# A change to a kernel

A Trainium2 kernel in raw Bass. Each change is traced through the code before it is run; then its result is given, and at the end why.

## The inputs

From the reference program:

~~~python
D_MODEL = 1024
BATCH = 1
SEQ = 512
DEPTH = 1
N_BRANCH = 3
MIX_W = D_MODEL // 2
RWKV_HEAD = 64
RWKV_HEADS = MIX_W // RWKV_HEAD
RWKV_DECAY_RANK = 64
RWKV_A_RANK = 64
RWKV_G_RANK = 128
RWKV_GN_EPS = RWKV_HEAD * 1e-5
S5_GROUP = 16
S5_GROUPS = MIX_W // S5_GROUP
S5_STATE = 64
GLA_HEADS = 4
GLA_DV = MIX_W // GLA_HEADS
GLA_DK = GLA_DV // 2
GLA_GATE_RANK = 16
GLA_GATE_NORM = 16.0
GLA_CHUNK = 64
N_MEM = 256
XA_HEADS = 4
XA_HEAD = D_MODEL // XA_HEADS
D_FF = 2816
CONV_W = 3
NORM_EPS = 1e-6
RWKV_SIZES = (MIX_W, MIX_W, MIX_W, RWKV_DECAY_RANK, RWKV_A_RANK, RWKV_G_RANK)
RWKV_COLS = 3 * MIX_W + RWKV_DECAY_RANK + RWKV_A_RANK + RWKV_G_RANK
S5_COLS = MIX_W
GLA_SIZES = (GLA_HEADS * GLA_DK, GLA_HEADS * GLA_DK, MIX_W, GLA_GATE_RANK, MIX_W)
GLA_COLS = 2 * GLA_HEADS * GLA_DK + 2 * MIX_W + GLA_GATE_RANK
GATE_COLS = N_BRANCH * D_MODEL
IN_SIZES = (RWKV_COLS, S5_COLS, GLA_COLS, GATE_COLS)
N_IN = RWKV_COLS + S5_COLS + GLA_COLS + GATE_COLS
DEPTH_2 = 2
def setup_inputs(seed=0):
    out = dict(first_inputs(seed))
    for name, value in second_inputs(seed + 1).items():
        if name != "x":
            out[name + "_2"] = value
    return out
def setup_inputs(seed=0):
    import zlib
    import numpy as np
    out = dict(_drawn_inputs(seed))
    spreads = {}
    factors = {'rw_w_up': 3.807,
     'rw_a0': 4.933,
     'rw_k_k': 8.0,
     'rw_k_a': 8.0,
     'rw_ln_w': 8.0,
     'rw_ln_b': 8.0,
     's5_a_re': 64.0,
     's5_a_im': 40.856,
     's5_b_re': 58.808,
     's5_b_im': 57.624,
     's5_c_re': 58.96,
     's5_c_im': 57.256,
     's5_log_step': 42.312,
     's5_b_glu': 8.0,
     'gla_norm': 8.0,
     'norm_mem': 8.0,
     'norm_xattn': 8.0,
     'norm_ffn': 3.951,
     'ffn_conv_b': 3.916,
     'ctx_2': 4.053,
     'norm_mix_w_2': 3.673,
     'attn_q_norm_2': 8.0,
     'attn_k_norm_2': 8.0,
     'hgrn_out_norm_2': 6.91,
     'norm_ffn_w_2': 3.218}
    for name, (base, spread) in spreads.items():
        noise = np.random.default_rng([zlib.crc32(name.encode()), seed]).standard_normal(out[name].shape)
        drawn = base * np.exp(spread * noise) if base else spread * noise
        out[name] = __import__('jax').numpy.asarray(drawn.astype(out[name].dtype))
    for name, factor in factors.items():
        out[name] = (out[name] * factor).astype(out[name].dtype)
    return out
~~~

## The kernel

This version passes the check below. Parts that the changes do not touch are left out, as marked.

~~~python
import itertools
import math
from contextlib import ExitStack, contextmanager
import numpy as np
import concourse.bass as bass
from concourse import mybir
from concourse.alu_op_type import AluOpType as ALU
F32 = mybir.dt.float32
F32R = mybir.dt.float32r
ACT = mybir.ActivationFunctionType
AX = mybir.AxisListType
P = 128
# ... lines 13 to 15 left out
CTX = 256
T = CTX + L
HALF = T // 2
MEM = 256
# ... lines 20 to 25 left out
NORM_EPS = 1e-6
GN_EPS = 64 * 1e-5
C = 64
# ... lines 29 to 32 left out
ADA_TILES = 2 * 6 * DT
ADA_WIDE = 512
ADA_QUADS = ADA_TILES * P // (4 * ADA_WIDE)
# ... lines 36 to 69 left out
        self.sem, self.base = sem, 0
    def at(self, k):
        return self.base + k
# ... lines 73 to 76 left out
        self.eng, self.sem, self.n = eng, count.sem, count.base
    def tick(self):
        self.n += 1
        return 1
    def now(self):
        return self.n
class Kernel:
# ... lines 84 to 123 left out
    def sb(self, name, shape, ctx=None, dtype=F32):
        self.made[name] = self.made.get(name, 0) + 1
        if self.made[name] > 1:
            name += f"_{self.made[name]}"
        return (ctx or self.ctx).enter_context(self.nc.sbuf_tensor(name, shape, dtype))
# ... lines 129 to 134 left out
    def const(self, name, a=0, w=None):
        w = dict(CONSTS)[name] if w is None else w
        return self.K[:, CCOL[name] + a:CCOL[name] + a + w]
# ... lines 138 to 166 left out
def build(k):
# ... lines 168 to 170 left out
    k.X = k.sb("residual", [P, DT, T])
# ... lines 172 to 177 left out
    k.BANKS = k.ctx.enter_context(nc.psum_tensor("banks", [P, 8, 512], F32))
    k.PS = [k.BANKS[:, b, :] for b in range(8)]
# ... lines 180 to 196 left out
def store(k):
    stored, summed = k.count("output_stored"), k.count("squares_summed")
    rooted, made = k.count("result_rooted"), k.count("result_normed")
    with ExitStack() as s:
        RS = k.sb("result_root", [P, L], s)
# ... lines 202 to 224 left out
    def __init__(self, k, name, width, ctx, first=0, tiles=DT):
        self.first = first
        self.hi = k.sb(name + "_high", [P, tiles, width], ctx, F32R)
        self.lo = k.sb(name + "_low", [P, tiles, width], ctx, F32R)
    def at(self, t, cols, rows=slice(0, P)):
        c = slice(cols.start - self.first, cols.stop - self.first)
        return self.hi[rows, t, c], self.lo[rows, t, c]
# ... lines 232 to 246 left out
class Layer:
# ... lines 248 to 273 left out
    def bank(self, at_):
# ... lines 275 to 319 left out
        half = (self.a1 - self.a0) // 2
# ... lines 321 to 331 left out
    def __init__(self, name, src, width, bank, part=0, scale=None, wait=None, held=None):
        self.name, self.src, self.width, self.bank = name, src, width, bank
        self.part, self.scale, self.wait, self.held = part, scale, wait, held
# ... lines 335 to 341 left out
    def __init__(self, name, src, width, bank, gain, dst, shift=None, on="vector", part=0, eps=NORM_EPS,
                 behind=None, root=None, scaled=None, depth=3, rest=DT,
                 partner=None):
        self.depth, self.rest, self.partner = depth, rest, partner
        self.name, self.src, self.width, self.bank, self.gain, self.dst = name, src, width, bank, gain, dst
# ... lines 347 to 490 left out
def linear(k, section, parts, evac, kt=DT, tiles=4, on="vector", per=1, beside=None, more=None,
# ... lines 492 to 506 left out
    first = lay.n0 if split else k.made_high
# ... lines 508 to 758 left out
    e.eng.activation(out, mean, ACT.Ln, scale=scale, bias=eps[0:out.shape[0], :]).then_inc(e.sem, e.tick())
    e.eng.wait_ge(e.sem, e.now())
    e.eng.activation(out, out, ACT.Exp, scale=-0.5).then_inc(e.sem, e.tick())
# ... lines 762 to 764 left out
    X = k.X
# ... lines 766 to 823 left out
        ends.update(squared=DT, squares_added=1, squares_summed=1, prepared=1)
# ... lines 825 to 857 left out
def at(buf, t, a=None, b=None):
    a = 0 if a is None else a
    b = buf.shape[2] if b is None else b
    return buf[:, t, a:b]
# ... lines 862 to 883 left out
def merge_branch(k, b, parts, M, G, T1):
    kept, taken = k.emptied["scalar"], k.count("s5_gates_taken")
# ... lines 886 to 938 left out
    half, c = n // 2 % 2, (n % 2) * 4 * ADA_WIDE
# ... lines 940 to 1057 left out
def rwkv_chunks(k, PR, B, KK, LX, Y, CW):
# ... lines 1059 to 1080 left out
    with ExitStack() as s:
# ... lines 1082 to 1092 left out
        banks = k.PS
# ... lines 1094 to 1097 left out
        nothing = k.count("no_rows_cleared")
# ... lines 1099 to 1102 left out
        def half(b, h):
            return banks[b][:, h * NH * C:(h + 1) * NH * C].rearrange("p (i n) -> p i n", n=C)
        def tokens(i):
            return slice(i * C, i * C + C)
        with k.stage() as (block, ends):
# ... lines 1108 to 1119 left out
            def _(a):
# ... lines 1121 to 1124 left out
                def exponentials(i):
                    tk = tokens(i)
                    if i:
                        a.wait_ge(*product("tokens", i - 1))
                    if i >= 2:
                        a.wait_ge(*vector("z", i - 2))
                    a.activation(EN, PR[:, 12:16, tk], ACT.Exp, scale=-1.0).then_inc(e.sem, e.tick())
                    a.activation(EX[i % 2][:], LX[:, :, tk], ACT.Exp).then_inc(e.sem, e.tick())
                    a.activation(EL[i % 2][:], PR[:, 12:16, tk], ACT.Exp).then_inc(e.sem, e.tick())
                    a.activation(EE[i % 2][:], PR[:, 12:16, i * C + C - 1:i * C + C], ACT.Exp).then_inc(e.sem, e.tick())
                    give()
# ... lines 1136 to 1252 left out
            def _(v):
# ... lines 1254 to 1331 left out
                bias = k.vec("ada_b", 0, ADA_TILES).rearrange("p (q j h a) -> p h j q a", j=4, h=4, a=1)
                for h in range(4):
                    turned = banks[0][:, h * P:(h + 1) * P].rearrange("p (j r) -> p j r", j=4)[:, :, 0:2 * ADA_QUADS]
                    turned = turned.rearrange("p j (q a) -> p j q a", a=2)
# ... lines 1336 to 1411 left out
def s5(k, Y, G, WG):
    with ExitStack() as s:
# ... lines 1414 to 1416 left out
        S = k.sb("s5_gate", [P, MT, L], s)
        kept, gated, taken = k.emptied["scalar"], k.count("s5_gated"), k.count("s5_gates_taken")
# ... lines 1419 to 1442 left out
def s5_states(k, U, Y, G, WG, s):
# ... lines 1444 to 1448 left out
    SC = k.sb("s5_c", [P, 2, ST, 32], s)
    SBT = k.sb("s5_b_states", [P, 2, ST, 32], s)
    FB = k.sb("s5_b_stepped", [P, 2, 4, P], s)
    SCL = k.sb("s5_c_stepped", [P, 2, ST, 32], s)
# ... lines 1453 to 1462 left out
    S = k.sb("s5_states", [P, 2, 2, LC], s)
    X = Q[:].rearrange("p a b n -> p a (b n)")
# ... lines 1465 to 1468 left out
    forced, turned, summed = k.count("products_ready"), k.count("operands_ready"), k.count("exps_ready")
# ... lines 1470 to 1515 left out
    def by_scalar(e, n):
        a = e.eng
        if n == 0:
            a.activation(W["t0"][:], k.vec("s5_step", 0, ST), ACT.Exp).then_inc(e.sem, e.tick())
# ... lines 1520 to 1522 left out
            a.activation(W["mag"][:], W["mag"][:], ACT.Exp).then_inc(e.sem, e.tick())
# ... lines 1524 to 1535 left out
    def by_vector(e, n):
# ... lines 1537 to 1612 left out
        if n == 2:
# ... lines 1614 to 1623 left out
            sc, scl = (x[:].rearrange("p c t n -> p c (t n)") for x in (SC, SCL))
            re, im = (LB[:, c:c + 1].rearrange("p c t n -> p c (t n)").to_broadcast([P, 2, ST * 32]) for c in range(2))
            t(scl, sc, re, ALU.mult).then_inc(e.sem, e.tick())
            t(X, sc, im, ALU.mult).then_inc(e.sem, e.tick())
# ... lines 1628 to 1647 left out
    kept = k.emptied["scalar"]
# ... lines 1649 to 1654 left out
    with k.stage() as (block, ends):
# ... lines 1656 to 1659 left out
        def _(g):
            e = k.engine(g, "gpsimd_steps", ends)
            for i in range(2, ST):
                a = ANG[:, i % 2]
                g.wait_ge(turns.sem, turns.at(i - 1))
                g.wait_ge(turned.sem, turned.at(i - 1))
# ... lines 1666 to 1672 left out
        def _(a):
            e = k.engine(a, "scalar_steps", ends)
            def keep_gate(n):
# ... lines 1676 to 1678 left out
                a.sem_inc(kept.sem, 1)
            own[1].high(e)
            for i in range(1, ST):
                if i + 1 < ST:
                    turn(e, i + 1, turns)
                if i >= 2:
                    a.wait_ge(angles.sem, angles.at(i - 1))
                    a.wait_ge(turned.sem, turned.at(i - 1))
# ... lines 1687 to 1701 left out
        def _(pe):
# ... lines 1703 to 1711 left out
            def half_gate(n, x0):
                p = own[n]
                if x0 == 0:
                    if n >= 2:
                        pe.wait_ge(kept.sem, inputs_kept + n - 1)
# ... lines 1717 to 1729 left out
            pe.wait_ge(kept.sem, inputs_kept)
# ... lines 1731 to 1733 left out
            for i in range(ST):
# ... lines 1735 to 1737 left out
                pe.wait_ge(turned.sem, turned.at(i + 1))
# ... lines 1739 to 1755 left out
        def _(v):
# ... lines 1757 to 1766 left out
            for i in range(ST):
# ... lines 1768 to 1791 left out
                v.sem_inc(turned.sem, 1)
# ... lines 1793 to 1796 left out
        ends.update(turns_ready=ST - 2, angles_ready=ST - 2, tables_ready=ST - 1, drive_used=ST, products_ready=ST,
                    operands_ready=ST, exps_ready=ST, exps_used=MT)
    k.made_high = k.made_low = lay.n0 + DT
    lay.end()
def gla(k, Y, GKD, WG, G, M):
# ... lines 1802 to 1805 left out
    turned, masked = k.count("gla_tokens_kept"), k.count("gla_scores_masked")
    evicted = k.emptied["scalar"]
    with ExitStack() as s:
# ... lines 1809 to 1811 left out
        KS = k.sb("gla_k_scaled", [P, 2, 2, L], s)
        KI, KL = KS[:, 0], KS[:, 1]
# ... lines 1814 to 1830 left out
        def half(e):
            return slice(C * e, C * e + C)
        def chunks(x):
            return x.rearrange("p t (c n) -> p t c n", n=C)
        def by_scalar(e, n):
            a = e.eng
            if n == 2:
# ... lines 1838 to 1840 left out
                a.activation(KI, KI, ACT.Exp, scale=-1.0).then_inc(e.sem, e.tick())
                a.wait_ge(e.sem, e.now())
                a.activation(KI, KI, ACT.Ln, bias=k.eps[1.0][:]).then_inc(e.sem, e.tick())
                a.wait_ge(e.sem, e.now())
                a.sem_inc(logged.sem, 1)
            if n == 5:
                a.wait_ge(left.sem, left.at(1))
                a.activation(Q, GB[:], ACT.Exp).then_inc(e.sem, e.tick())
                a.activation(KI, GB[:], ACT.Exp, scale=-1.0).then_inc(e.sem, e.tick())
                a.wait_ge(e.sem, e.now())
                a.sem_inc(exps.sem, 1)
            if n == 6:
                a.activation(KL, KL, ACT.Exp).then_inc(e.sem, e.tick())
                a.activation(EE[:], last, ACT.Exp).then_inc(e.sem, e.tick())
# ... lines 1855 to 1865 left out
            if n == 11:
# ... lines 1867 to 1877 left out
                a.sem_inc(turned.sem, 1)
        def by_vector(e, n):
# ... lines 1880 to 1892 left out
            if n == 3:
# ... lines 1894 to 1896 left out
                for t in range(2):
                    v.tensor_tensor_scan(GB[:, t, :], k.const("reset", 0, L), KI[:, t, :], 0.0, ALU.mult, ALU.add).then_inc(e.sem, e.tick())
# ... lines 1899 to 1912 left out
            if n == 8:
                v.wait_ge(exps.sem, exps.at(2))
                v.tensor_tensor(KL, PG[:, 2:4, :], KL, ALU.mult).then_inc(e.sem, e.tick())
# ... lines 1916 to 1968 left out
def gla_outputs(k, KT, W, R, EE, SQ, PG, Y, parts):
    NCK = L // C
    turned, masked = k.count("gla_tokens_kept"), k.count("gla_scores_masked")
# ... lines 1972 to 1974 left out
    def half(e):
        return slice(C * e, C * e + C)
# ... lines 1977 to 1979 left out
    def by_tensor(pe, n):
        if n == 0:
            pe.wait_ge(turned.sem, 1)
# ... lines 1983 to 2028 left out
    def by_scalar(e, n):
# ... lines 2030 to 2034 left out
        if n == 5:
            a.wait_ge(summed.sem, 1)
            for h in range(4):
                a.activation(SQ[:, h, :], k.PS[4 + h], ACT.Ln, scale=1.0 / P, bias=k.eps[1e-5][:]).then_inc(e.sem, e.tick())
            a.wait_ge(e.sem, e.now())
            a.activation(SQ, SQ, ACT.Exp, scale=-0.5).then_inc(e.sem, e.tick())
# ... lines 2041 to 2047 left out
def cross_attention(k):
    X = k.X
    context_loaded = k.count("context_loaded")
    with ExitStack() as s0:
        H = Split(k, "normed", L, s0, first=CTX)
        with ExitStack() as s:
# ... lines 2054 to 2081 left out
            jobs = []
            for h in range(4):
                jobs.append(Job(q=[Q[:, 2 * h + d, :] for d in range(2)], k=[KT[:, 2 * h + d, :] for d in range(2)],
                                keys=MEM, queries=L,
# ... lines 2086 to 2095 left out
class Job:
    def __init__(self, q, k, keys, queries, v, out):
        self.q, self.k, self.keys, self.queries, self.v, self.out = q, k, keys, queries, v, out
def attention(k, jobs, scale):
    units = [(j, qt) for j, job in enumerate(jobs) for qt in range(job.queries // P)]
    last_of = {}
    for u, (j, qt) in enumerate(units):
        last_of[j] = u
    n_units = len(units)
    kmax = max(j.keys for j in jobs)
    qmax = max(j.queries for j in jobs)
    outs = [(j, o) for j, job in enumerate(jobs) for o in range(len(job.out))]
    first_out = {}
    for n, (j, o) in enumerate(outs):
        first_out.setdefault(j, n)
    scored, maxed, exped, normed, turned, kept_s, kept_v, made, taken = (k.count(x) for x in (
# ... lines 2112 to 2123 stand in the diff
            def _(pe):
# ... lines 2125 to 2154 stand in the diff
                            pe.wait_ge(taken.sem, taken.at(n - 1))
                        r = job.out[o]
                        base = r.partition_start
                        ps = k.PS[6 + n % 2][base:base + r.hi.shape[0], 0:job.queries]
                        for c in range(job.keys // P):
                            mm = pe.matmul(ps, job.v[o](c), PT[:, j % 2, c, 0:job.queries], start=(c == 0),
                                           stop=(c == job.keys // P - 1))
# ... lines 2162 to 2170 stand in the diff
                        turn(u)
            @block.vector
# ... lines 2173 to 2185 stand in the diff
                    v.sem_inc(maxed.sem, 1)
                def out(j):
                    job = jobs[j]
                    for o in range(len(job.out)):
                        n = first_out[j] + o
                        v.wait_ge(made.sem, made.at(n + 1))
                        r = job.out[o]
                        base = r.partition_start
                        ps = k.PS[6 + n % 2][base:base + r.hi.shape[0], 0:job.queries]
                        if n >= 2:
                            v.wait_ge(parted.sem, parted.at(n - 1))
                        v.tensor_copy(OS[base:base + r.hi.shape[0], n % 2, 0:job.queries], ps).then_inc(e.sem, e.tick())
# ... lines 2198 to 2205 stand in the diff
                    v.tensor_scalar(probs, probs, RS[:, x], None, ALU.mult).then_inc(normed.sem, 1)
# ... lines 2207 to 2224 stand in the diff
                ends["vector_steps"] = e.n - k.dve_steps.base
            @block.gpsimd
            def _(g):
                e = k.engine(g, "gpsimd_steps", ends)
                for n, (j, o) in enumerate(outs):
                    r = jobs[j].out[o]
                    base = r.partition_start
                    x = OS[base:base + r.hi.shape[0], n % 2, 0:jobs[j].queries]
# ... lines 2233 to 2235 left out
                    low_part(e, r.lo, x, r.hi)
                    g.wait_ge(e.sem, e.now())
                    g.sem_inc(parted.sem, 1)
                ends["gpsimd_steps"] = e.n - k.pool_steps.base
            @block.scalar
# ... lines 2241 to 2253 stand in the diff
                def keep(u):
                    j, qt = units[u]
# ... lines 2256 to 2274 stand in the diff
    squashed = k.count("squashed")
    with ExitStack() as s:
        U = Split(k, "ffn_hidden", L, s, first=CTX, tiles=FT)
        with ExitStack() as s1:
            H = Split(k, "normed", L, s1, first=CTX)
# ... lines 2280 to 2308 left out
        before = evicted.base - 2 * FT
# ... lines 2310 to 2322 left out
def second_block(k):
    s = k.arena2
    X = k.X
# ... lines 2326 to 2344 left out
    def swiglu_latent(up, down, layer):
        with ExitStack() as s1:
            U = Split(k, "ffn_hidden", L, s1, first=CTX, tiles=FT)
            with ExitStack() as s2:
                H = Split(k, "normed", L, s2, first=CTX)
# ... lines 2350 to 2371 left out
    def swiglu(H, layer, thirds):
        with ExitStack() as s1:
# ... lines 2374 to 2389 left out
            first = modulated(H.at, layer, 1, 1)
# ... lines 2391 to 2400 left out
    with ExitStack() as s1:
        H = Split(k, "normed", T, s1)
# ... lines 2403 to 2410 left out
    with ExitStack() as s1:
        OH = k.sb("hgrn_out", [P, DT, L], s1)
        with ExitStack() as s2:
            H = Split(k, "normed", T, s2)
# ... lines 2415 to 2421 left out
def gqa(k, H, lead):
    with ExitStack() as s:
        Q = k.sb("gq_queries", [P, DT, T], s)
        V = k.sb("gq_values", [P, T // P, 256], s)
        KH, KL = (k.sb("gq_keys_" + x, [P, 4, T], s, F32R) for x in ("high", "low"))
        s1 = s.enter_context(ExitStack())
        K = k.sb("gq_keys", [P, 2, T], s1)
        both = [H.operand(LAT), H.operand(CTX_)]
# ... lines 2430 to 2453 left out
def pair_attention(k, Q, KH, KL, V, H, scale):
    pairs = [(t, LAT, T) for t in range(DT)] + [(t, CTX_, CTX) for t in range(DT)]
    groups = [(j, qt) for j, (t, cols, keys) in enumerate(pairs) for qt in range((cols.stop - cols.start) // P)]
    units = [(g, p) for g in range(len(groups)) for p in range(2)]
    last_group = {}
    for g, (j, qt) in enumerate(groups):
        last_group[j] = g
    n_units, n_groups, n_pairs = len(units), len(groups), len(pairs)
    scored, maxed, exped, inverted, normed, turned, kept_s, kept_v, multiplied, high_taken, low_taken = (
        k.count(x) for x in ("scores_ready", "maximum_ready", "exps_ready", "sums_inverted", "probs_ready", "probs_turned",
                             "turned_kept_scalar", "turned_kept_vector", "group_multiplied",
                             "output_high_taken", "products_taken"))
    rounded, parted = k.count("queries_rounded"), k.count("queries_parted")
    with ExitStack() as s:
        QS = k.sb("pa_queries", [P, 2 * QUERIES_AHEAD, P], s, F32R)
        PB = k.sb("pa_probs", [P, 3, T], s)
        PT = k.sb("pa_turned", [P, 2, 2, T // P, P], s)
        MX, NM, SM, RS = (k.sb("pa_" + x, [P, 4], s) for x in ("max", "bias", "sum", "inverse"))
        flat = k.BANKS[:].rearrange("p b n -> p (b n)")
        def of(u):
            g, p = units[u]
            j, qt = groups[g]
            t, cols, keys = pairs[j]
            return g, p, j, qt, t, cols, keys
        def queries(u):
            g, p, j, qt, t, cols, keys = of(u)
            return Q[rows(p), t, cols.start + qt * P:cols.start + qt * P + P]
        def split_at(keys):
            n = keys // P
            return n, (n * 2 + 2) // 3 if n > 2 else 1
        def rows(p):
            return slice(64 * p, 64 * p + 64)
        with k.stage() as (block, ends):
            @block.tensor
            def _(pe):
                def score(u):
                    g, p, j, qt, t, cols, keys = of(u)
                    pe.wait_ge(parted.sem, parted.at(u + 1))
                    if u >= 2:
                        pe.wait_ge(exped.sem, exped.at(u - 1))
                    b, kv = 2 * (u % 2), 2 * (t // 4) + p
                    q = QS[:, u % (2 * QUERIES_AHEAD), :]
                    for c in range(0, keys, 512):
                        w = min(512, keys - c)
                        pe.matmul(k.PS[b + c // 512][:, 0:w], q, KH[:, kv, c:c + w], start=True, stop=False)
                        mm = pe.matmul(k.PS[b + c // 512][:, 0:w], q, KL[:, kv, c:c + w], start=False, stop=True)
                    mm.then_inc(scored.sem, 1)
                def turn(u):
                    keys = of(u)[6]
                    n, a = split_at(keys)
                    pe.wait_ge(normed.sem, normed.at(u + 1))
                    if u:
                        pe.wait_ge(kept_s.sem, kept_s.at(u))
                        pe.wait_ge(kept_v.sem, kept_v.at(u))
                    for c in range(n):
                        x = c if c < a else c - a
                        mm = pe.transpose(k.PS[4 + (c >= a)][:, x * P:x * P + P],
                                          PB[:, u % 3, c * P:c * P + P], k.const("ident"))
                    mm.then_inc(turned.sem, 1)
                def multiply(g):
                    j, qt = groups[g]
                    t, cols, keys = pairs[j]
                    pe.wait_ge(kept_s.sem, kept_s.at(2 * g + 2))
                    pe.wait_ge(kept_v.sem, kept_v.at(2 * g + 2))
                    if qt == 0 and j >= 2:
                        pe.wait_ge(high_taken.sem, high_taken.at(j - 1))
                        pe.wait_ge(low_taken.sem, low_taken.at(j - 1))
                    n = keys // P
                    for c in range(n):
                        for p in range(2):
                            kv = 2 * (t // 4) + p
                            mm = pe.matmul(k.PS[6 + j % 2][rows(p), qt * P:qt * P + P], V[:, c, 64 * kv:64 * kv + 64],
                                           PT[:, g % 2, p, c, :], start=(c == 0), stop=(c == n - 1))
                    mm.then_inc(multiplied.sem, 1)
                score(0)
                score(1)
                for u in range(n_units + 3):
                    if u + 2 < n_units:
                        score(u + 2)
                    if u % 2 == 1 and u >= 3 and (u - 3) // 2 < n_groups:
                        multiply((u - 3) // 2)
                    if u < n_units:
                        turn(u)
            @block.vector
            def _(v):
                e = k.engine(v, "vector_steps", ends)
                def maximum(u):
                    keys = of(u)[6]
                    b, x = 2 * (u % 2), slice(u % 4, u % 4 + 1)
                    v.wait_ge(scored.sem, scored.at(u + 1))
                    v.tensor_reduce(MX[:, x], flat[:, b * 512:b * 512 + keys], AX.X, ALU.max).then_inc(e.sem, e.tick())
                    v.wait_ge(e.sem, e.now())
                    v.tensor_scalar(NM[:, x], MX[:, x], -scale, None, ALU.mult).then_inc(maxed.sem, 1)
                def invert(u):
                    x = slice(u % 4, u % 4 + 1)
                    v.wait_ge(exped.sem, exped.at(u + 1))
                    v.reciprocal(RS[:, x], SM[:, x]).then_inc(inverted.sem, 1)
                def keep(u):
                    g, p, j, qt, t, cols, keys = of(u)
                    n, a = split_at(keys)
                    v.wait_ge(turned.sem, turned.at(u + 1))
                    if p == 0 and g >= 2:
                        v.wait_ge(multiplied.sem, multiplied.at(g - 1))
                    v.tensor_copy(PT[:, g % 2, p, a:n, :],
                                  k.PS[5][:, 0:(n - a) * P].rearrange("p (c n) -> p c n", n=P)).then_inc(kept_v.sem, 1)
                def low(j):
                    t, cols, keys = pairs[j]
                    hi, lo = H.at(t, cols)
                    v.wait_ge(high_taken.sem, high_taken.at(j + 1))
                    v.tensor_tensor(lo, k.PS[6 + j % 2][:, 0:cols.stop - cols.start], hi.bitcast(F32),
                                    ALU.subtract).then_inc(low_taken.sem, 1)
                maximum(0)
                for u in range(n_units + 6):
                    if u + 1 < n_units:
                        maximum(u + 1)
                    if u < n_units:
                        invert(u)
                    if 1 <= u <= n_units:
# ... lines 2572 to 2579 left out
            def _(g):
# ... lines 2581 to 2588 left out
                for u in range(n_units):
                    if u and u + QUERIES_AHEAD - 1 < n_units:
                        g.wait_ge(normed.sem, normed.at(u))
                        part(u + QUERIES_AHEAD - 1)
                    x = slice(u % 4, u % 4 + 1)
                    probs = PB[:, u % 3, 0:of(u)[6]]
                    g.wait_ge(inverted.sem, inverted.at(u + 1))
                    g.tensor_scalar(probs, probs, RS[:, x], 1.0, ALU.mult, ALU.mult).then_inc(normed.sem, 1)
            @block.scalar
            def _(a):
                e = k.engine(a, "scalar_steps", ends)
                def part(u):
                    p, x = units[u][1], u % (2 * QUERIES_AHEAD)
                    if u >= 2 * QUERIES_AHEAD:
                        a.wait_ge(scored.sem, scored.at(u - 2 * QUERIES_AHEAD + 1))
                    a.activation(QS[rows(p), x, :], queries(u), ACT.Copy).then_inc(rounded.sem, 1)
                def exponentials(u):
                    keys = of(u)[6]
                    b, x = 2 * (u % 2), slice(u % 4, u % 4 + 1)
                    a.wait_ge(maxed.sem, maxed.at(u + 1))
                    if u >= 3:
                        a.wait_ge(turned.sem, turned.at(u - 2))
                    a.activation(PB[:, u % 3, 0:keys], flat[:, b * 512:b * 512 + keys], ACT.Exp, scale=scale, bias=NM[:, x],
                                 accum_out=SM[:, x]).then_inc(e.sem, e.tick())
                    a.wait_ge(e.sem, e.now())
                    a.sem_inc(exped.sem, 1)
                def keep(u):
                    g, p, j, qt, t, cols, keys = of(u)
                    n, c = split_at(keys)
                    a.wait_ge(turned.sem, turned.at(u + 1))
                    if p == 0 and g >= 2:
                        a.wait_ge(multiplied.sem, multiplied.at(g - 1))
                    a.activation(PT[:, g % 2, p, 0:c, :], k.PS[4][:, 0:c * P].rearrange("p (c n) -> p c n", n=P),
                                 ACT.Copy).then_inc(kept_s.sem, 1)
                def high(j):
                    t, cols, keys = pairs[j]
                    a.wait_ge(multiplied.sem, multiplied.at(last_group[j] + 1))
                    a.activation(H.at(t, cols)[0], k.PS[6 + j % 2][:, 0:cols.stop - cols.start],
                                 ACT.Copy).then_inc(high_taken.sem, 1)
                for u in range(QUERIES_AHEAD):
                    part(u)
                exponentials(0)
                for u in range(n_units + 6):
                    if u + 1 < n_units:
                        exponentials(u + 1)
                    if 1 <= u <= n_units:
                        keep(u - 1)
                    if u + QUERIES_AHEAD < n_units:
# ... lines 2637 to 2646 left out
class HeadNorms:
    def __init__(self, k, tiles, KH, KL, V, stack):
        self.k, self.tiles, self.KH, self.KL = k, tiles, KH, KL
        (self.squared, self.summed, self.logged, self.rooted, self.normed, self.swapped, self.turned, self.keyed) = (
            k.count("head_" + x) for x in ("squares_ready", "squares_summed", "logs_taken", "roots_ready", "tiles_normed",
                                           "pairs_swapped", "tiles_turned", "keys_rounded"))
# ... lines 2653 to 2670 left out
    def root(self, e, x):
        r = self.SQ[:, x % 2].rearrange("p (a n) -> p a n", a=2)
        e.eng.wait_ge(self.summed.sem, self.summed.at(x + 1))
        e.eng.activation(r, self.k.BANKS[:, 4:6, 0:T // 2], ACT.Ln, scale=1.0 / 64,
                         bias=self.k.eps[NORM_EPS][:]).then_inc(e.sem, e.tick())
        e.eng.wait_ge(e.sem, e.now())
        e.eng.sem_inc(self.logged.sem, 1)
        e.eng.activation(r, r, ACT.Exp, scale=-0.5).then_inc(e.sem, e.tick())
# ... lines 2679 to 2686 left out
    def swap(self, pe, x):
        pe.wait_ge(self.normed.sem, self.normed.at(x + 1))
        if x >= 2:
            pe.wait_ge(self.turned.sem, self.turned.at(x - 1))
        pe.matmul(self.k.PS[6 + x % 2], self.k.const("swap"), self.tiles[x][0][:, LAT]).then_inc(self.swapped.sem, 1)
    def rope(self, e, x):
# ... lines 2693 to 2701 left out
        v.sem_inc(self.turned.sem, 1)
# ... lines 2703 to 2707 left out
    def keys_high(self, e, m):
        e.eng.wait_ge(self.turned.sem, self.turned.at(DT + m + 1))
        for r, own, head in self.key_halves(m):
            e.eng.activation(self.KH[r, head, :], self.tiles[DT + m][0][own, :], ACT.Copy).then_inc(e.sem, e.tick())
# ... lines 2712 to 2762 left out
def hgrn(k, H, OH, norm_of):
    C2 = 2 * C
    NCH, NHALF = T // C2, T // C
    LCH, LHALF = L // C2, L // C
# ... lines 2767 to 2803 left out
    def bank(h, key):
# ... lines 2805 to 2807 left out
    with ExitStack() as s:
        def sb(name, shape, dtype=F32):
            return k.sb("hg_" + name, shape, s, dtype)
        XF = k.X[:].rearrange("p t n -> p (t n)")
        KI = XF[:, 0:2 * LHALF * NS * C].rearrange("p (d c b n) -> p d c b n", d=2, c=LHALF, b=NS)
# ... lines 2813 to 2817 left out
        FS, KS, KE = (sb(x, [P, 2, T]) for x in ("decay", "k", "k_end"))
        VS = sb("v", [P, T])
        QD, QF = sb("q_sub", [P, 2, L]), sb("q_full", [P, 2, L])
        KH = sb("k_half", [P, 2, LCH, C])
        EE, EC = sb("half_ends", [P, 2, NHALF]), sb("chunk_ends", [P, 2, NCH])
        KT, VT = sb("k_tok", [P, 2, 5, P]), sb("v_tok", [P, NCH, P])
        AT = sb("scores", [P, LCH, C2])
        SS = sb("states", [P, 2, LCH, P])
# ... lines 2826 to 2828 left out
        flat = SS[:].rearrange("p a c n -> p (a c n)")
# ... lines 2830 to 2842 left out
        with k.stage() as (block, ends):
# ... lines 2844 to 2883 left out
            def _(pe):
# ... lines 2885 to 2933 left out
                def scores(h, d):
                    pe.wait_ge(n["keys_scaled"].sem, n["keys_scaled"].at(2 * h + d + 1))
                    pe.wait_ge(n["queries_scaled"].sem, n["queries_scaled"].at(2 * h + d + 1))
                    ps = fill(h, ("scores", d, 0))
                    for c in range(LCH):
                        for b in range(NS):
                            for x in range(2):
                                t0 = c * C2 + x * C + b * SUB
                                pe.matmul(ps[x * C:x * C + C, t0:t0 + SUB], KI[:, d, 2 * c + x, b, :], QD[:, d, t0:t0 + SUB])
                    for c in range(LCH):
                        r, t0 = slice(d * C, d * C + C), c * C2 + (1 - d) * C
                        mm = pe.matmul(ps[r, t0:t0 + C], KH[:, d, c, :], QH[:, d, c, :])
                    filled(mm)
# ... lines 2947 to 2995 left out
            def _(a):
# ... lines 2997 to 3036 left out
                def exponentials(h, d):
                    if h >= heads:
                        return
                    if h and d == 0:
                        a.wait_ge(*full(h - 1, ("out", 0, 0)))
                    a.wait_ge(n["left_ready"].sem, n["left_ready"].at(2 * h + d + 1))
                    lat = halves(FS[:, d, :])[:, NHALF - LHALF:, :]
                    for b in range(NS):
                        w = slice(0, SUB * (b + 1)) if d == 0 else slice(SUB * b, C)
                        if b == (0 if d == 0 else NS - 1):
                            a.activation(KI[:, d, :, b, w], lat[:, :, w], ACT.Exp, scale=-1.0).then_inc(e.sem, e.tick())
                        else:
                            a.activation(KI[:, d, :, b, w], KI[:, d, :, b, w], ACT.Exp).then_inc(e.sem, e.tick())
                    a.activation(KE[:, d, :], KE[:, d, :], ACT.Exp).then_inc(e.sem, e.tick())
                    a.activation(EE[:, d, :], halves(FS[:, d, :])[:, :, C - 1 if d == 0 else 0], ACT.Exp).then_inc(e.sem, e.tick())
                    a.activation(QD[:, d, :], QD[:, d, :], ACT.Exp).then_inc(e.sem, e.tick())
                    a.activation(QF[:, d, :], FS[:, d, LAT], ACT.Exp).then_inc(e.sem, e.tick())
                    a.wait_ge(e.sem, e.now())
                    a.sem_inc(n["left_exp"].sem, 1)
                def keep_values(h):
                    for b, (c0, c1) in enumerate(((0, 4), (4, NCH))):
                        a.wait_ge(*full(h, ("v_tok", 0, b)))
                        ps = bank(h, ("v_tok", 0, b))[:, 0:(c1 - c0) * P].rearrange("p (c n) -> p c n", n=P)
                        a.activation(VT[:, c0:c1, :], ps, ACT.Copy).then_inc(n["cleared_by_scalar"].sem, 1)
                def root_log(h):
                    a.wait_ge(*full(h, ("norm", 0, 0)))
                    a.activation(SQ[:], bank(h, ("norm", 0, 0)), ACT.Ln, scale=1.0 / P,
                                 bias=k.eps[NORM_EPS][:]).then_inc(n["cleared_by_scalar"].sem, 1)
                def root(h):
                    a.wait_ge(*cleared(use(h, ("norm", 0, 0))))
                    a.activation(SQ[:], SQ[:], ACT.Exp, scale=-0.5).then_inc(n["head_rooted"].sem, 1)
                scalar_norms(k, e, norms, summed, lambda: None)
                a.wait_ge(back.sem, back.at(1))
                a.activation(LT[:, 1:3, :], LT[:, 1:3, :], ACT.Exp).then_inc(done.sem, 1)
# ... lines 3071 to 3099 left out
            def _(v):
# ... lines 3101 to 3134 left out
                def lefts(h):
# ... lines 3136 to 3138 left out
                    for d in range(2):
                        order = FS[:, d, :] if d == 0 else FS[:, d, ::-1]
                        v.tensor_tensor_scan(order, k.const("reset"), order, 0.0, ALU.mult, ALU.add).then_inc(e.sem, e.tick())
# ... lines 3142 to 3165 left out
                def scale_keys(h, d):
# ... lines 3167 to 3178 left out
                    v.tensor_copy(KH[:, d], ke[:, NCH - LCH:, d, :]).then_inc(e.sem, e.tick())
# ... lines 3180 to 3199 left out
                def mask(h, d):
                    v.wait_ge(*full(h, ("scores", d, 0)))
# ... lines 3202 to 3225 left out
                            v.tensor_scalar(SS[:, d, 0, :], bank(h, ("update", d, 0))[:, 0:P], EC[:, d, c:c + 1], None,
                                            ALU.mult).then_inc(e.sem, e.tick())
# ... lines 3228 to 3234 left out
                def take(h):
                    v.wait_ge(*full(h, ("out", 0, 0)))
                    v.tensor_copy(OH[:, h, :], bank(h, ("out", 0, 0))).then_inc(e.sem, e.tick())
# ... lines 3238 to 3360 left out
    q, kk, v, gkd, go, gates = (w[:, :256], w[:, 256:512], w[:, 512:1024], w[:, 1024:1040], w[:, 1040:1552],
                                w[:, 1552:])
# ... lines 3363 to 3421 left out
~~~

## The check

Each version is built for the chip and then run in the instruction-level simulator with its race detector on. The run must end, and the outputs must be finite and agree with the reference within bounds. A version can fail by a data race, a semaphore race, a deadlock, NaN or inf, wrong values, a read of memory that it has not written, or a refusal by the build. The simulator fills memory that was never written with NaN and refuses most reads of bytes that still belong to an earlier tile.

## Change 1, to the kernel above

~~~diff
--- before.py
+++ after.py
@@ -2112,12 +2112,18 @@
         "scores_ready", "maximum_ready", "exps_ready", "probs_ready", "probs_turned", "turned_kept_scalar",
         "turned_kept_vector", "products_ready", "products_taken"))
     with ExitStack() as s:
-        PB = k.sb("at_probs", [P, 2, kmax], s)
+        PB = k.sb("at_probs", [P, 4, kmax], s)
         PT = k.sb("at_turned", [P, 2, kmax // P, qmax], s)
         OS = k.sb("at_out", [P, 2, qmax], s)
         parted = k.count("output_parted")
-        MX, NM, SM, RS = (k.sb("at_" + x, [P, 2], s) for x in ("max", "bias", "sum", "inverse"))
+        MX, NM, SM, RS = (k.sb("at_" + x, [P, 4], s) for x in ("max", "bias", "sum", "inverse"))
         with k.stage() as (block, ends):
+            def scores(u):
+                return k.PS[u % 4][:, 0:jobs[units[u][0]].keys]
+            def turned_tiles(u):
+                return k.PS[4 + u % 2][:, 0:jobs[units[u][0]].keys]
+            def kept(u):
+                return ((kept_s if u % 2 == 0 else kept_v).sem, (kept_s if u % 2 == 0 else kept_v).at(u // 2 + 1))
             def finished(u):
                 return units[u][0] if 0 <= u < n_units and last_of[units[u][0]] == u else None
             @block.tensor
@@ -2125,30 +2131,25 @@
                 def score(u):
                     j, qt = units[u]
                     job = jobs[j]
-                    if u >= 2:
-                        pe.wait_ge(exped.sem, exped.at(u - 1))
-                    b = 2 * (u % 2)
-                    for c in range(0, job.keys, 512):
-                        w = min(512, job.keys - c)
-                        for n, (q, kk) in enumerate(zip(job.q, job.k)):
-                            mm = pe.matmul(k.PS[b + c // 512][:, 0:w], q[:, qt * P:qt * P + P], kk[:, c:c + w],
-                                           start=(n == 0), stop=(n == len(job.q) - 1))
+                    if u >= 4:
+                        pe.wait_ge(exped.sem, exped.at(u - 3))
+                    for n, (q, kk) in enumerate(zip(job.q, job.k)):
+                        mm = pe.matmul(scores(u), q[:, qt * P:qt * P + P], kk, start=(n == 0), stop=(n == len(job.q) - 1))
                     mm.then_inc(scored.sem, 1)
                 def turn(u):
                     job = jobs[units[u][0]]
                     pe.wait_ge(normed.sem, normed.at(u + 1))
-                    if u:
-                        pe.wait_ge(kept_s.sem, kept_s.at(u))
-                        pe.wait_ge(kept_v.sem, kept_v.at(u))
+                    if u >= 2:
+                        pe.wait_ge(*kept(u - 2))
                     for c in range(job.keys // P):
-                        mm = pe.transpose(k.PS[4 + c % 2][:, (c // 2) * P:(c // 2) * P + P],
-                                          PB[:, u % 2, c * P:c * P + P], k.const("ident"))
+                        mm = pe.transpose(turned_tiles(u)[:, c * P:c * P + P],
+                                          PB[:, u % 4, c * P:c * P + P], k.const("ident"))
                     mm.then_inc(turned.sem, 1)
                 def product(j):
                     job = jobs[j]
                     u = last_of[j]
-                    pe.wait_ge(kept_s.sem, kept_s.at(u + 1))
-                    pe.wait_ge(kept_v.sem, kept_v.at(u + 1))
+                    pe.wait_ge(*kept(u - 1))
+                    pe.wait_ge(*kept(u))
                     for o in range(len(job.out)):
                         n = first_out[j] + o
                         if n >= 2:
@@ -2162,9 +2163,10 @@
                         mm.then_inc(made.sem, 1)
                 score(0)
                 score(1)
+                score(2)
                 for u in range(n_units + 2):
-                    if u + 2 < n_units:
-                        score(u + 2)
+                    if u + 3 < n_units:
+                        score(u + 3)
                     if finished(u - 2) is not None:
                         product(finished(u - 2))
                     if u < n_units:
@@ -2173,13 +2175,11 @@
             def _(v):
                 e = k.engine(v, "vector_steps", ends)
                 def maximum(u):
-                    job = jobs[units[u][0]]
-                    b, x = 2 * (u % 2), slice(u % 2, u % 2 + 1)
+                    x = slice(u % 4, u % 4 + 1)
                     v.wait_ge(scored.sem, scored.at(u + 1))
-                    sc = k.BANKS[:].rearrange("p b n -> p (b n)")[:, b * 512:b * 512 + job.keys]
-                    if u >= 2:
-                        v.wait_ge(exped.sem, exped.at(u - 1))
-                    v.tensor_reduce(MX[:, x], sc, AX.X, ALU.max).then_inc(e.sem, e.tick())
+                    if u >= 4:
+                        v.wait_ge(exped.sem, exped.at(u - 3))
+                    v.tensor_reduce(MX[:, x], scores(u), AX.X, ALU.max).then_inc(e.sem, e.tick())
                     v.wait_ge(e.sem, e.now())
                     v.tensor_scalar(NM[:, x], MX[:, x], -scale, None, ALU.mult).then_inc(e.sem, e.tick())
                     v.wait_ge(e.sem, e.now())
@@ -2198,8 +2198,8 @@
                         v.wait_ge(e.sem, e.now())
                         v.sem_inc(taken.sem, 1)
                 def normalise(u):
-                    x = slice(u % 2, u % 2 + 1)
-                    probs = PB[:, u % 2, 0:jobs[units[u][0]].keys]
+                    x = slice(u % 4, u % 4 + 1)
+                    probs = PB[:, u % 4, 0:jobs[units[u][0]].keys]
                     v.wait_ge(exped.sem, exped.at(u + 1))
                     v.reciprocal(RS[:, x], SM[:, x]).then_inc(e.sem, e.tick())
                     v.wait_ge(e.sem, e.now())
@@ -2207,18 +2207,18 @@
                 def keep(u):
                     j, qt = units[u]
                     v.wait_ge(turned.sem, turned.at(u + 1))
-                    if qt == 0 and j >= 2:
+                    if qt < 2 and j >= 2:
                         v.wait_ge(made.sem, made.at(first_out[j - 1]))
-                    n = jobs[j].keys // P // 2
-                    v.tensor_copy(PT[:, j % 2, 1:2 * n:2, qt * P:qt * P + P],
-                                  k.PS[5][:, 0:n * P].rearrange("p (c n) -> p c n", n=P)).then_inc(kept_v.sem, 1)
+                    v.tensor_copy(PT[:, j % 2, 0:jobs[j].keys // P, qt * P:qt * P + P],
+                                  turned_tiles(u).rearrange("p (c n) -> p c n", n=P)).then_inc(kept_v.sem, 1)
                 maximum(0)
+                maximum(1)
                 for u in range(n_units + 3):
-                    if u + 1 < n_units:
-                        maximum(u + 1)
+                    if u + 2 < n_units:
+                        maximum(u + 2)
                     if u < n_units:
                         normalise(u)
-                    if 1 <= u <= n_units:
+                    if 1 <= u <= n_units and u % 2 == 0:
                         keep(u - 1)
                     if finished(u - 3) is not None:
                         out(finished(u - 3))
@@ -2241,13 +2241,11 @@
             def _(a):
                 e = k.engine(a, "scalar_steps", ends)
                 def exponentials(u):
-                    job = jobs[units[u][0]]
-                    b, x = 2 * (u % 2), slice(u % 2, u % 2 + 1)
+                    x = slice(u % 4, u % 4 + 1)
                     a.wait_ge(maxed.sem, maxed.at(u + 1))
-                    if u >= 2:
-                        a.wait_ge(turned.sem, turned.at(u - 1))
-                    sc = k.BANKS[:].rearrange("p b n -> p (b n)")[:, b * 512:b * 512 + job.keys]
-                    a.activation(PB[:, u % 2, 0:job.keys], sc, ACT.Exp, scale=scale, bias=NM[:, x],
+                    if u >= 4:
+                        a.wait_ge(turned.sem, turned.at(u - 3))
+                    a.activation(PB[:, u % 4, 0:jobs[units[u][0]].keys], scores(u), ACT.Exp, scale=scale, bias=NM[:, x],
                                  accum_out=SM[:, x]).then_inc(e.sem, e.tick())
                     a.wait_ge(e.sem, e.now())
                     a.sem_inc(exped.sem, 1)
@@ -2256,19 +2254,19 @@
                     a.wait_ge(turned.sem, turned.at(u + 1))
                     if qt == 0 and j >= 2:
                         a.wait_ge(made.sem, made.at(first_out[j - 1]))
-                    n = jobs[j].keys // P // 2
-                    a.activation(PT[:, j % 2, 0:2 * n:2, qt * P:qt * P + P],
-                                 k.PS[4][:, 0:n * P].rearrange("p (c n) -> p c n", n=P),
+                    a.activation(PT[:, j % 2, 0:jobs[j].keys // P, qt * P:qt * P + P],
+                                 turned_tiles(u).rearrange("p (c n) -> p c n", n=P),
                                  ACT.Copy).then_inc(kept_s.sem, 1)
                 exponentials(0)
+                exponentials(1)
                 for u in range(n_units + 1):
-                    if u >= 1:
+                    if u % 2:
                         keep(u - 1)
-                    if u + 1 < n_units:
-                        exponentials(u + 1)
+                    if u + 2 < n_units:
+                        exponentials(u + 2)
                 ends["scalar_steps"] = e.n - k.act_steps.base
             ends.update(output_parted=len(outs), scores_ready=n_units, maximum_ready=n_units, exps_ready=n_units, probs_ready=n_units,
-                        probs_turned=n_units, turned_kept_scalar=n_units, turned_kept_vector=n_units,
+                        probs_turned=n_units, turned_kept_scalar=n_units // 2, turned_kept_vector=n_units // 2,
                         products_ready=len(outs), products_taken=len(outs))
 def conv_ffn(k):
     X = k.X
~~~

### Trace

1. Hunks in order.
 - Buffers: `PB` goes from [P,2,kmax] to [P,4,kmax]. `MX`, `NM`, `SM`, `RS` go from [P,2] to [P,4]. New helpers are `scores(u)` (bank u%4), `turned_tiles(u)` (bank 4+u%2) and `kept(u)` (`kept_s` for even u, `kept_v` for odd).
 - Tensor `score`: one bank per unit, wait at u>=4. `turn`: both transposes go into one bank, wait on `kept(u-2)`. `product`: waits on `kept(u-1)` and `kept(u)`.
 - Tensor loop: scores run three ahead.
 - Vector `maximum` and `normalise`: slot u%4, exped wait at u>=4.
 - Vector `keep`: whole tile, odd units only, made-wait at qt<2. Maxima run two ahead.
 - Scalar `exponentials`: slot u%4, turned wait at u>=4. `keep`: whole tile, even units only. Exponentials run two ahead.
 - `ends`: `turned_kept_*` becomes n_units//2.

2. Sizes. `jobs` has 4 heads, `keys=MEM` = 256, and `queries=L`, with SEQ = 512 in the inputs. So each job has 4 query tiles and there are 16 units, with last_of = 3, 7, 11, 15. XA_HEAD = 256 gives 2 output tiles per job, so 8 outs if `out=` (left out) lists them so. A unit's scores take 256 fp32, 1 KiB, half of a 2 KiB bank. Banks 0-3 hold scores, 4-5 turned tiles, 6-7 products: no overlap.

3. Operand shapes. `mm = pe.matmul(scores(u), q[...], kk, ...)` passes all of `kk` instead of `kk[:, c:c+w]`. `k=[KT[:, 2 * h + d, :] ...]` is the full last dimension of KT, whose declaration is left out. With the job's keys equal to MEM it is 256 wide if KT is sized to the memory; nothing printed contradicts that.
 Is a chunk loop now missing? Before, `range(0, 256, 512)` had one trip with w = 256, so the work is the same.

4. Score bank reuse. score(4) writes bank 0 after `exped.at(1)`, which means exponentials(0) finished: the scalar engine runs `a.wait_ge(e.sem, e.now())` and then `a.sem_inc(exped.sem, 1)`. exponentials(0) waited on `maxed.at(1)`, so the vector read of bank 0 ended as well. For u = 9: `exped.at(6)` means units 0..5 are done, and unit 5 used bank 1 = 9%4. For u = 15: `exped.at(12)`, unit 11, bank 3.
 Can the vector and scalar engines collide on one score bank? maximum(u) precedes exponentials(u) through maxed and follows the exponential of u-4 through PE's wait. Units in flight differ by less than 4, so no bank is shared.

5. Turned banks. The former code put c = 0 in bank 4 and c = 1 in bank 5. Now both transposes land in `turned_tiles(u)[:, c*P:c*P+P]` of one bank.
 Does the second one's start spoil the first? The Trainium skill, PSUM page, says that starting clears bits and not data, and that transposes packed into one bank are fine because nothing accumulates. Both complete in PE order, so the increment on the last covers both.
 turn(2) rewrites bank 4 after `kept(0)` = (`kept_s`, at(1)), the scalar copy of unit 0. turn(3) rewrites bank 5 after `kept(1)` = (`kept_v`, at(1)). turn(15) waits on `kept(13)` = `kept_v` at(7): odd units 1, 3, ..., 13 are seven. Even units touch only bank 4 with the scalar engine, odd ones only bank 5 with the vector engine.

6. Which keeps run? Scalar: `if u % 2: keep(u - 1)` for u in 0..16 gives u = 1, 3, ..., 15, units 0, 2, ..., 14, eight increments. Vector: `1 <= u <= n_units and u % 2 == 0` gives u = 2, 4, ..., 16, units 1, 3, ..., 15, eight increments. `ends` states 16//2 = 8 for both, which agrees; each semaphore has a single incrementing engine and the bases for later uses of the same names stay right.

7. PT. Unit u writes PT[:, j%2, 0:2, its qt columns]; the view `"p (c n) -> p c n"` puts transposed tile c at index c, the index product reads with `PT[:, j % 2, c, 0:job.queries]`. product(0) waits on `kept(2)` = `kept_s` at(2), units 0 and 2, and `kept(3)` = `kept_v` at(2), units 1 and 3. All four columns are covered. product(3): `kept(14)` = at(8), `kept(15)` = at(8).
 Can a write to PT pass product(j-2)? For j = 2 the first scalar unit is 8, qt = 0, with a wait on `made.at(first_out[1])` = at(2), both outputs of job 0. The first vector unit is 9, qt = 1: the old test `qt == 0` would never fire there, but `qt < 2` does. Units 10 and 11 follow on those same queues after the waits.

8. PB slots. exponentials(4) writes slot 0 after `turned.at(1)`, so turn(0) has read it. exponentials(15) waits on `turned.at(12)`, unit 11, slot 3. The in-place normalise of the old unit precedes its turn through normed. `PB[:, u % 4, ...]` is used by all three engines alike.

9. Small columns. NM[u%4]: maximum(u) waits on `exped.at(u-3)`, so exponentials(u-4), its reader, has ended. SM[u%4]: exponentials(u) follows turn(u-4), which followed normed(u-4), after the reciprocal that read SM.
 RS is the suspicious one, because the vector engine never waits on normed: could reciprocal(4) overwrite RS column 0 while the multiply of unit 0 still reads it? normalise(4) waits on `exped.at(5)`; exponentials(4) waited on `turned.at(1)`; turn(0) waited on `normed.at(1)`, set when that multiply completed. The chain orders them. MX is rewritten only after `v.wait_ge(e.sem, e.now())` closed its multiply into NM.

10. Deadlock, start. PE issues scores 0, 1, 2, then 3 without a wait, then waits for normed 1. Vector runs maxima 0, 1, 2, then normalise(0), which needs exponentials(0). Scalar runs exponentials 0, 1, 2, then keep(0), which needs turn(0). turn(0) needs only normalise(0), already reachable. Vector trip 1 takes maximum(3), score already issued. PE trip 1 issues score(4) after exped 1, then turn(1).

11. Middle, PE trip 9: score(12) needs exped 9, exponentials(8), issued by scalar in trip 6. finished(7) calls product(1), which needs `kept(6)` from scalar trip 7 and `kept(7)` from vector trip 8. Vector trip 8 needs score(10) from PE trip 7, exponentials(8), and turn(7) from PE trip 7. Scalar trip 7 keeps unit 6, turned in PE trip 6. product(1) also needs taken from out(0), vector trip 6. turn(9) then needs normalise(9) and `kept(7)`. Every need points back.
 Scalar keep(8), trip 9, needs made 2 from product(0), PE trip 5. Vector keep(9), trip 10, likewise.

12. End. Vector trip 14 is `maximum(16)`-guarded. PE trip 17 calls product(3), needing vector keep(15) from trip 16. Vector trip 16's keep(15) needs turn(15), PE trip 15. Vector trip 18 calls out(3), after made 8. The loop lengths 18 and 19 reach these trips; no engine waits for a unit that never runs.

13. Legality and space. The vector and scalar engines may read PSUM; their outputs go to SBUF PT in fp32, with [P,2,P] on both sides. PB grows 2·256·4 = 2048 bytes per partition and the four small buffers 8 bytes each at least. The rest of the stack is left out, so the total cannot be formed; the growth is small.

14. Weighing. No ordering, count or index fault was found. The riskiest new access is the vector write of unit 9 into PT half 0, closed by `if qt < 2 and j >= 2`; next is the RS reuse, closed by `a.wait_ge(turned.sem, turned.at(u - 3))`. What remains are the unseen SBUF total and KT's width. The forecast is that the version passes.

Verdict before the run: it passes the check (chance of passing: 92 in 100).

### Result

The version passed the check.

## Why change 1 passed

A near version failed with a data race:

~~~text
PsumBankConflict: PSUM bank conflict (core 0): PE WRITE(banks) and the earlier Activation READ(banks) both use PSUM bank 4, partitions 0-31, and nothing orders them: the earlier instruction is Activation instruction #474 and engine PE is only synchronized with Activation instructions through #472.
Prior Instruction I-9898 : ACT Activation wait:S[probs_turned]>=1 out=[dt.float32@at_turned_set:[[2048, 128], [1, 128]]] in=[dt.float32@banks_set+2048:[[4096, 128], [1, 128]], 0, 1, 0] func=ActivationFunctionType.Copy  update:S[turned_kept_scalar]++1
[cut]
~~~

From that version to this one (the hunks that bear on the fault; 9 others are left out):

~~~diff
--- before.py
+++ after.py
@@ -2121,7 +2121,8 @@
             def scores(u):
                 return k.PS[u % 4][:, 0:jobs[units[u][0]].keys]
-            def half(bank, u, n):
-                x = 256 * (u % 2)
-                return k.PS[bank][:, x:x + n * P]
+            def turned_tiles(u):
+                return k.PS[4 + u % 2][:, 0:jobs[units[u][0]].keys]
+            def kept(u):
+                return ((kept_s if u % 2 == 0 else kept_v).sem, (kept_s if u % 2 == 0 else kept_v).at(u // 2 + 1))
             def finished(u):
                 return units[u][0] if 0 <= u < n_units and last_of[units[u][0]] == u else None
@@ -2140,8 +2141,7 @@
                     pe.wait_ge(normed.sem, normed.at(u + 1))
                     if u >= 2:
-                        pe.wait_ge(kept_s.sem, kept_s.at(u - 1))
-                        pe.wait_ge(kept_v.sem, kept_v.at(u - 1))
+                        pe.wait_ge(*kept(u - 2))
                     for c in range(job.keys // P):
-                        mm = pe.transpose(half(4 + c % 2, u, c // 2 + 1)[:, (c // 2) * P:],
+                        mm = pe.transpose(turned_tiles(u)[:, c * P:c * P + P],
                                           PB[:, u % 4, c * P:c * P + P], k.const("ident"))
                     mm.then_inc(turned.sem, 1)
@@ -2208,9 +2208,8 @@
                     j, qt = units[u]
                     v.wait_ge(turned.sem, turned.at(u + 1))
-                    if qt == 0 and j >= 2:
+                    if qt < 2 and j >= 2:
                         v.wait_ge(made.sem, made.at(first_out[j - 1]))
-                    n = jobs[j].keys // P // 2
-                    v.tensor_copy(PT[:, j % 2, 1:2 * n:2, qt * P:qt * P + P],
-                                  half(5, u, n).rearrange("p (c n) -> p c n", n=P)).then_inc(kept_v.sem, 1)
+                    v.tensor_copy(PT[:, j % 2, 0:jobs[j].keys // P, qt * P:qt * P + P],
+                                  turned_tiles(u).rearrange("p (c n) -> p c n", n=P)).then_inc(kept_v.sem, 1)
                 maximum(0)
                 maximum(1)
@@ -2220,5 +2219,5 @@
                     if u < n_units:
                         normalise(u)
-                    if 1 <= u <= n_units:
+                    if 1 <= u <= n_units and u % 2 == 0:
                         keep(u - 1)
                     if finished(u - 3) is not None:
@@ -2256,12 +2255,11 @@
                     if qt == 0 and j >= 2:
                         a.wait_ge(made.sem, made.at(first_out[j - 1]))
-                    n = jobs[j].keys // P // 2
-                    a.activation(PT[:, j % 2, 0:2 * n:2, qt * P:qt * P + P],
-                                 half(4, u, n).rearrange("p (c n) -> p c n", n=P),
+                    a.activation(PT[:, j % 2, 0:jobs[j].keys // P, qt * P:qt * P + P],
+                                 turned_tiles(u).rearrange("p (c n) -> p c n", n=P),
                                  ACT.Copy).then_inc(kept_s.sem, 1)
                 exponentials(0)
                 exponentials(1)
                 for u in range(n_units + 1):
-                    if u >= 1:
+                    if u % 2:
                         keep(u - 1)
                     if u + 2 < n_units:
~~~

The easiest place to break was the turned tiles, because `if u >= 2:` lets PE run turn(1) without waiting for any keep of unit 0. `return k.PS[4 + u % 2][:, 0:jobs[units[u][0]].keys]` keeps this right. Turn(1) writes bank 5 while the scalar copy of unit 0 reads bank 4. Turn(2) returns to bank 4 only after `pe.wait_ge(*kept(u - 2))`, the copy of unit 0.

The near version shared each bank between successive units, with `x = 256 * (u % 2)` in `half`. Its message names the Activation read: element offset 2048 is 4 × 512, bank 4, 128 columns wide, after `S[probs_turned]>=1`, which is keep(0). The PE write is not printed in full. It is likely turn(1), which wrote columns 256 to 383 of bank 4 with no wait on that copy. Disjoint columns do not help.

The rule is in the Trainium skill's PSUM page: two engines must be kept apart by bank and 32-partition quadrant, not by address. The message applies it: "PSUM bank 4, partitions 0-31, and nothing orders them".

Whole tiles in one bank would also let the scalar and vector copies meet. The parity tests `if u % 2:` and `u % 2 == 0` give each bank one reader, and `kept` counts each engine's units by `u // 2 + 1`.

The trace in hindsight. The forecast was right. Step 5 decided it: units alternate banks, each bank has one copying engine, and turn(2) waits for the copy of unit 0. Steps 6 and 7 support it: eight keeps per engine match `n_units // 2`, and `if qt < 2 and j >= 2` catches unit 9, the vector engine's first unit of job 2. 

Steps 2 and 3 rested on left-out lines: the value of `L`, the length of `out=` and the width of KT. Step 13 left the SBUF total open. The pass settles that the build accepted the space and the operands, and that the outputs agree; it does not confirm the individual counts or anything about a chip, which is not run.

To carry over. When a wait on PSUM evacuation is relaxed from one unit back to two, check that consecutive units use different banks, not different columns of one bank, and that the new wait counts only the units the copying engine of that bank really keeps.
